# Attention on the PE: split waits and matmul order for the logits and the weighted values

A Trainium2 kernel in raw Bass, reviewed for correctness before it was run.

## The reference

~~~python
import jax, jax.numpy as jnp
from jax import lax
import numpy as np
D_MODEL = 1024
BATCH = 1
SEQ = 1024
DEPTH = 2
N_A_LAYERS = DEPTH // 2
N_B_LAYERS = DEPTH - N_A_LAYERS
CHUNK = 128
SGU_WIDTH = D_MODEL
SGU_GROUPS = 8
SGU_GROUP_DIM = SGU_WIDTH // SGU_GROUPS
HEAD_DIM = 64
N_Q_HEADS = D_MODEL // HEAD_DIM
N_KV_HEADS = 4
Q_PER_KV = N_Q_HEADS // N_KV_HEADS
WINDOW = 128
BLOCK = WINDOW
D_FF = ((8 * D_MODEL // 3 + 255) // 256) * 256
CONV_WIDTH = 3
EPS = 1e-6
kernel_name = "yoco_gmlp_swa_sink_convffn"
def rms_norm(x, g):
    xf = x.astype(jnp.float32)
    y = xf * lax.rsqrt(jnp.mean(xf * xf, axis=-1, keepdims=True) + EPS)
    return (y * g.astype(jnp.float32)).astype(x.dtype)
def alibi_slopes(n_heads):
    h = jnp.arange(1, n_heads + 1, dtype=jnp.float32)
    return jnp.exp2(-8.0 * h / n_heads)
def causal_depthwise_conv(h, w, b):
    c = h.shape[-1]
    y = lax.conv_general_dilated(
        h, w[:, None, :].astype(h.dtype), window_strides=(1,),
        padding=[(CONV_WIDTH - 1, 0)], dimension_numbers=("NWC", "WIO", "NWC"),
        feature_group_count=c)
    return y + b.astype(h.dtype)
def conv_ffn(x, g_norm, w_in, conv_w, conv_b, w_out):
    h = rms_norm(x, g_norm)
    hu = causal_depthwise_conv(h @ w_in, conv_w, conv_b)
    gate, up = jnp.split(hu, 2, axis=-1)
    return (jax.nn.silu(gate) * up) @ w_out
def chunked_sgu(x, g_norm, w_in, g_v, w_s, b_s, w_out):
    b, s, _ = x.shape
    nc = s // CHUNK
    h = rms_norm(x, g_norm)
    z = jax.nn.gelu(h @ w_in, approximate=False)
    u, v = jnp.split(z, 2, axis=-1)
    v = rms_norm(v, g_v).reshape(b, nc, CHUNK, SGU_GROUPS, SGU_GROUP_DIM)
    tril = jnp.tril(jnp.ones((CHUNK, CHUNK), dtype=bool))
    w_causal = jnp.where(tril[None], w_s, 0).astype(v.dtype)
    sv = jnp.einsum("gts,bnsgc->bntgc", w_causal, v) + b_s.T.astype(v.dtype)[None, None, :, :, None]
    y = u.reshape(b, nc, CHUNK, SGU_GROUPS, SGU_GROUP_DIM) * sv
    return y.reshape(b, s, SGU_WIDTH) @ w_out
def to_band(t):
    b, s, hk, hd = t.shape
    blk = t.reshape(b, s // BLOCK, BLOCK, hk, hd)
    prev = jnp.pad(blk[:, :-1], ((0, 0), (1, 0), (0, 0), (0, 0), (0, 0)))
    return jnp.concatenate([prev, blk], axis=2)
def shared_kv(x, g_kv, w_kv, g_k):
    b, s, _ = x.shape
    kv = rms_norm(x, g_kv) @ w_kv
    k, v = jnp.split(kv, 2, axis=-1)
    k = rms_norm(k.reshape(b, s, N_KV_HEADS, HEAD_DIM), g_k)
    v = v.reshape(b, s, N_KV_HEADS, HEAD_DIM)
    return to_band(k), to_band(v)
def swa_sink_attention(x, k_band, v_band, g_norm, w_q, g_q, sinks, w_o):
    b, s, _ = x.shape
    nb = s // BLOCK
    q = (rms_norm(x, g_norm) @ w_q).reshape(b, s, N_Q_HEADS, HEAD_DIM)
    q = rms_norm(q, g_q).reshape(b, nb, BLOCK, N_KV_HEADS, Q_PER_KV, HEAD_DIM)
    logits = jnp.einsum("bntkgd,bnskd->bnkgts", q, k_band).astype(jnp.float32)
    logits = logits * (HEAD_DIM ** -0.5)
    t_idx = jnp.arange(BLOCK)[:, None]
    j_idx = jnp.arange(2 * BLOCK)[None, :]
    dist = t_idx + BLOCK - j_idx
    in_window = (dist >= 0) & (dist < WINDOW)
    first_blk = (jnp.arange(nb) == 0)[:, None, None] & (j_idx < BLOCK)[None]
    mask = in_window[None] & ~first_blk
    slopes = alibi_slopes(N_Q_HEADS).reshape(N_KV_HEADS, Q_PER_KV)
    bias = -slopes[:, :, None, None] * dist.astype(jnp.float32)[None, None]
    logits = jnp.where(mask[None, :, None, None], logits + bias[None, None], -jnp.inf)
    sink = sinks.astype(jnp.float32).reshape(N_KV_HEADS, Q_PER_KV)[None, None, :, :, None, None]
    m = jnp.maximum(jnp.max(logits, axis=-1, keepdims=True), sink)
    p = jnp.exp(logits - m)
    denom = jnp.sum(p, axis=-1, keepdims=True) + jnp.exp(sink - m)
    p = (p / denom).astype(v_band.dtype)
    o = jnp.einsum("bnkgts,bnskd->bntkgd", p, v_band).reshape(b, s, N_Q_HEADS * HEAD_DIM)
    return o @ w_o
def setup_inputs(seed: int = 0) -> dict:
    key = jax.random.key(seed)
    ks = jax.random.split(key, 20)
    def nrm(k, shape, scale):
        return jax.random.normal(k, shape, jnp.float32) * scale
    def gain(k, shape):
        return 1.0 + 0.1 * jax.random.normal(k, shape, jnp.float32)
    qd = N_Q_HEADS * HEAD_DIM
    return {
        "x": nrm(ks[0], (BATCH, SEQ, D_MODEL), 1.0),
        "a_norm": gain(ks[1], (N_A_LAYERS, D_MODEL)),
        "a_w_in": nrm(ks[2], (N_A_LAYERS, D_MODEL, 2 * SGU_WIDTH), D_MODEL ** -0.5),
        "a_v_norm": gain(ks[3], (N_A_LAYERS, SGU_WIDTH)),
        "a_w_s": nrm(ks[4], (N_A_LAYERS, SGU_GROUPS, CHUNK, CHUNK), CHUNK ** -0.5),
        "a_b_s": gain(ks[5], (N_A_LAYERS, SGU_GROUPS, CHUNK)),
        "a_w_out": nrm(ks[6], (N_A_LAYERS, SGU_WIDTH, D_MODEL), SGU_WIDTH ** -0.5),
        "f_norm": gain(ks[7], (DEPTH, D_MODEL)),
        "f_w_in": nrm(ks[8], (DEPTH, D_MODEL, 2 * D_FF), D_MODEL ** -0.5),
        "f_conv_w": nrm(ks[9], (DEPTH, CONV_WIDTH, 2 * D_FF), CONV_WIDTH ** -0.5),
        "f_conv_b": nrm(ks[10], (DEPTH, 2 * D_FF), 0.02),
        "f_w_out": nrm(ks[11], (DEPTH, D_FF, D_MODEL), D_FF ** -0.5),
        "kv_norm": gain(ks[12], (D_MODEL,)),
        "w_kv": nrm(ks[13], (D_MODEL, 2 * N_KV_HEADS * HEAD_DIM), D_MODEL ** -0.5),
        "k_norm": gain(ks[14], (HEAD_DIM,)),
        "b_norm": gain(ks[15], (N_B_LAYERS, D_MODEL)),
        "b_w_q": nrm(ks[16], (N_B_LAYERS, D_MODEL, qd), D_MODEL ** -0.5),
        "b_q_norm": gain(ks[17], (N_B_LAYERS, HEAD_DIM)),
        "b_sinks": nrm(ks[18], (N_B_LAYERS, N_Q_HEADS), 1.0),
        "b_w_o": nrm(ks[19], (N_B_LAYERS, qd, D_MODEL), qd ** -0.5),
    }
def reference(x, a_norm, a_w_in, a_v_norm, a_w_s, a_b_s, a_w_out,
              f_norm, f_w_in, f_conv_w, f_conv_b, f_w_out,
              kv_norm, w_kv, k_norm,
              b_norm, b_w_q, b_q_norm, b_sinks, b_w_o):
    k_band = None
    v_band = None
    for layer in range(DEPTH):
        if layer < N_A_LAYERS:
            i = layer
            x = x + chunked_sgu(x, a_norm[i], a_w_in[i], a_v_norm[i], a_w_s[i], a_b_s[i], a_w_out[i])
        else:
            j = layer - N_A_LAYERS
            x = x + swa_sink_attention(x, k_band, v_band, b_norm[j], b_w_q[j], b_q_norm[j],
                                       b_sinks[j], b_w_o[j])
        x = x + conv_ffn(x, f_norm[layer], f_w_in[layer], f_conv_w[layer], f_conv_b[layer],
                         f_w_out[layer])
        if layer == N_A_LAYERS - 1:
            k_band, v_band = shared_kv(x, kv_norm, w_kv, k_norm)
    return x
_drawn_inputs = setup_inputs
def setup_inputs(seed=0):
    import zlib
    import numpy as np
    out = dict(_drawn_inputs(seed))
    spreads = {}
    factors = {'f_conv_b': 3.245, 'k_norm': 3.597, 'b_norm': 3.514, 'b_q_norm': 3.514, 'b_sinks': 8.0}
    for name, (base, spread) in spreads.items():
        noise = np.random.default_rng([zlib.crc32(name.encode()), seed]).standard_normal(out[name].shape)
        drawn = base * np.exp(spread * noise) if base else spread * noise
        out[name] = __import__('jax').numpy.asarray(drawn.astype(out[name].dtype))
    for name, factor in factors.items():
        out[name] = (out[name] * factor).astype(out[name].dtype)
    return out
~~~

## The kernel before

This version passed the check below.

Parts that the change does not touch are left out, as marked.

~~~python
from contextlib import ExitStack
import concourse.bass as bass
from concourse import mybir
P = 128
D = 1024
T = 1024
KT = D // P
NCH = T // P
HALF = T // 2
HD = 64
NKV = 4
QPK = 4
FF = 2816
FT = FF // P
PAIRS = FT // 2
HB = 1024
RING = 2
EPS = 1e-6
MASKED = 1e30
ALU = mybir.AluOpType
ACT = mybir.ActivationFunctionType
F32 = mybir.dt.float32
F32R = mybir.dt.float32r
AX_X = mybir.AxisListType.X
COL_A_NORM = 0
COL_F_NORM = COL_A_NORM + KT
COL_KV_NORM = COL_F_NORM + 2 * KT
COL_B_NORM = COL_KV_NORM + KT
COL_A_V = COL_B_NORM + KT
COL_QG = COL_A_V + KT
COL_KG = COL_QG + 1
COL_SINK = COL_KG + 1
COL_CONV = COL_SINK + 16
N_PARAM = COL_CONV + 2 * 4 * 2 * FT
R_BANK = ((6, 7), (2, 5), (6, 7), (2, 5))
SPREAD_AT = {0: 0, 1: 2, 3: 4}
LOADS_BEFORE_KV = 4 * KT // 2
ADDED = (0, 14, 30, 44)
OUTS_A = 2 * KT
COLS_A = D // 512
COLS_ALL = (D + 2 * NKV * HD + D) // 512
TILES_A = KT // 2
BANKS_A = OUTS_A // 2
BANKS_B = BANKS_A + NKV * KT
ARENA = 212800
SUB = 4 * P
FIRST = ((0, 0, 1), (0, 1, 2), (0, 2, 4), (1, 0, 2), (1, 2, 4))
FIRST_AT = {0: 1, 1: 2, 4: 3}
RING_F = 7
LEAD = 5
QUADS = 2 * PAIRS
STEPS = 7 * PAIRS
PLAIN_W = 8
PLAIN_P = 16
FW_IN = PLAIN_W + 7 * (QUADS - 2)
FW = FW_IN + STEPS
PROD_IN = PLAIN_P + 7 * (QUADS - 2)
PROD_F = PROD_IN + STEPS
COPIES = 8 + 2 * (QUADS - 2)
ADDS = 5 * (QUADS - 2)
LOADS_F = QUADS // 2
B11, B21, T1, T4, B22, T2, T3, B12 = range(8)
SUMS = ("S1", "S2", "S3", "S4")
RAW = {"A11": 0, "A12": 1, "A22": 3}
PRODUCTS = {"P1": ("A11", B11, 0, True), "P6": ("S2", T2, 1, True), "P2": ("A12", B21, 0, False),
            "P7": ("S3", T3, 1, False), "P5": ("S1", T1, 2, True), "P4": ("A22", T4, 1, False),
            "P3": ("S4", B22, 2, False)}
ORDER = ("P1", "P6", "P2", "P7", "P5", "P4", "P3")
STEADY = [(q, p) for q in range(2) for p in ORDER]
PLAIN_BANK = (((0, 1), (6, 7)), ((3, 4), (2, 1)))
PLAIN_AT = {(0, 0, 0): 1, (0, 1, 0): 2, (1, 0, 0): 3, (1, 1, 0): 4, (0, 0, 1): 5, (0, 1, 1): 6, (1, 0, 1): 7, (1, 1, 1): 8}
TOKENS_BESIDE = ((), (), (0,), (1,), (2,), (3,), (4, 5), (6, 7))
TAIL = 6 * PAIRS
BANKS_U, BANKS_V = (0, 1, 6, 7), (2, 3, 4, 5)
A12, A11, A21, A22 = range(4)
DIRECT = 10
LG_FIRST = 6
V_SLOTS = ((0, 1), (2, 3), (4, 5), (6,), (7,))
OUT_STEPS = ("P2", "P1", "P5", "P6", "P4", "P7", "P3")
OUT_DIRECT = {0: (0, A12), 1: (PAIRS, A11), 4: (2 * PAIRS, A22)}
OUT_SUMMED = {2: 32, 3: 48, 6: 64}
OUT_TARGETS = (((0, 0, 1),), ((0, 0, 1),), ((1, 0, -1), (1, 4, 1)), ((1, 0, 1),), ((0, 4, 1),),
               ((0, 4, -1), (1, 4, -1)), ((1, 0, 1),))
OUT_ADDS = [(s, d, half, first + d, sign) for s in range(7) for d in range(4) for half, first, sign in OUT_TARGETS[s]]
TOKEN_GROUPS = ((0, 4), (4, 8), (8, PAIRS))
PRIOR = (9, 10, 13, 11, 12, 15, 16)
# ... lines 87 to 105 left out
class Count:
    def __init__(self, start=0):
        self.start, self.n, self.i, self.stride, self.first = start, 0, None, 0, 0
    def add(self, k=1):
        self.n += k
        return self.now()
    def now(self, off=0):
        v = self.start + self.n + off
        return v if self.i is None else self.i * self.stride + v
# ... lines 115 to 123 left out
def build(nc, x_t, w_av, w_au, w_ao, w_f_in, w_f_out, w_kv, w_q, w_o, w_s, b_s, params, c_dram, x_dram, out_t):
    ctx = ExitStack()
    with ctx:
        def sem(name):
            return ctx.enter_context(nc.semaphore(name))
        start = (nc.sbuf_base + 31) // 32 * 32
        plan = [0]
        ctx.enter_context(nc.sbuf_tensor("arena", [P, ARENA // 4], F32))
# ... lines 132 to 229 left out
        banks = ctx.enter_context(nc.psum_tensor("banks", [P, 8, HALF], F32))
# ... lines 231 to 365 left out
        def _(sp):
# ... lines 367 to 374 left out
            def x_load(half, *ks):
                tok = slice(half * HALF, (half + 1) * HALF)
                for k in ks:
                    to = gains_landed if half == 0 and k == 0 else x_landed[half][k // 2]
                    sp.dma_start(xT[:, half, k, :], x_t[k * P:(k + 1) * P, tok]).then_inc(to, 16)
            def first_piece(p):
                slot, k0, k1 = FIRST[p]
# ... lines 382 to 431 left out
            def ffn(layer):
                w0, d0 = FW * layer - 6, FT * layer
                w2, p2 = FW * layer + FW_IN, PROD_F * layer + PROD_IN
                def store(i, r):
                    done = i * 2 + (d0 + 2 - r)
                    to = c_dram[bass.ds(i * 2 + (d0 + r), 1), :, :].rearrange("a p t -> (a p) t")
                    sp.wait_ge(c_done, done)
                    sp.dma_start(to, y_row(1, r)).then_inc(c_stored[r], 16)
                c0, f0 = STEPS * layer, 36 * layer
                def direct(m):
# ... lines 442 to 554 left out
        def _(pool):
# ... lines 556 to 593 left out
            def out_sums(layer):
                p2, w2 = PROD_F * layer + PROD_IN, FW * layer + FW_IN
                sums, s3s = 64 * layer, 32 * layer
                def block(g, b):
                    k0, k1 = TOKEN_GROUPS[g]
                    return w_f_out[layer * PAIRS + k0:layer * PAIRS + k1, :, b * SUB:(b + 1) * SUB].rearrange("k p c -> p k c")
                def tiles(to, g):
                    k0, k1 = TOKEN_GROUPS[g]
                    return to[:, k0:k1, :]
# ... lines 603 to 633 left out
            nc.gpsimd.iota(dist[:, :, :], pattern=[[-P, 2], [-1, P]], base=P, channel_multiplier=1,
                           allow_small_or_imprecise_dtypes=True).then_inc(consts_done, 1)
            pool.wait_ge(consts_done, 4)
            nc.gpsimd.affine_select(out=dist[:, 0, :], in_=dist[:, 0, :], compare_op=ALU.is_gt, fill=MASKED,
# ... lines 638 to 651 left out
            blk, vds = Count(), Count()
            def q_lower(j, n, off):
                pool.wait_ge(q2_hi_done, blk.now(off))
                nc.gpsimd.tensor_tensor(q2[:, :, 1, :],
                                        q_sb[:, bass.ds(j, 1), n, :].rearrange("p a (h d) -> p (a h) d", d=HD),
                                        q2[:, :, 0, :].bitcast(F32), ALU.subtract).then_inc(q2_ready, 1)
            def v_lower(j, part):
                t = slice(4 * part, 4 * part + 4)
                pool.wait_ge(vd_hi_done, vds.add())
                nc.gpsimd.tensor_tensor(vd_lo[:, t, :, :], twice(vv_sb[:, t, bass.ds(j * HD, HD)]),
                                        vd_hi[:, t, :, :].bitcast(F32), ALU.subtract).then_inc(vd_ready, 1)
            def split(slot):
                pool.wait_ge(w_hi_done[slot], use[slot].add())
                nc.gpsimd.tensor_tensor(w_lo[:, slot, :], w_raw[:, slot, :], w_hi[:, slot, :].bitcast(F32),
                                        ALU.subtract).then_inc(w_ready[slot], 1)
            def probabilities(block, n):
# ... lines 668 to 670 left out
                nc.gpsimd.tensor_tensor(p, p, small[:, 4 + n % 2, 16:20].unsqueeze(2)
                                        .broadcast_to([P, QPK, P * (2 - b0)]), ALU.mult).then_inc(p_done, 1)
            def core(j):
                for n in range(NCH):
# ... lines 675 to 700 left out
        def _(act):
# ... lines 702 to 884 left out
            def ffn(layer, norm):
# ... lines 886 to 888 left out
                conv = COL_CONV + layer * 8 * FT
                def upper(i, n, second=False):
                    q, p = STEADY[n % 14]
                    source = PRODUCTS[p][0]
# ... lines 893 to 905 left out
                def copy(i, q, r, product):
                    act.wait_ge(prod_full, product)
                    act.wait_ge(taps_done, i * 4 + (k0 + 2 * q - 2 - r))
                    nc.scalar.activation(z_part(q, r, 0), banks[:, 3 * q, :], ACT.Copy).then_inc(z_copied, 1)
                def tap(i, q, r, plain=False):
                    if plain:
                        act.wait_ge(z_copied, COPIES * layer + PLAIN_AT[q, r, 1])
# ... lines 913 to 924 left out
                def silu(i, r):
                    act.wait_ge(taps_done, i * 4 + (k0 + 2 - r))
                    nc.scalar.activation(y_row(0, r), y_row(0, r), ACT.Silu).then_inc(silu_done, 1)
                def body(i, more=True, second=False):
                    for q in range(2):
                        n = 7 * q
# ... lines 931 to 1050 left out
                with act.Fori(2, PAIRS - 1) as i:
                    body(i)
                body(PAIRS - 1, False)
                out_phase()
            ffn(0, 1)
# ... lines 1056 to 1089 left out
            blk = Count()
            grp = Count()
            o_outs = Count(BANKS_A)
            def q_copy(off, bank=6):
                act.wait_ge(qT_full, blk.now(off))
                nc.scalar.activation(qT[:, :, :].rearrange("p h t -> p (h t)"), flat(bank, 1),
                                     ACT.Copy).then_inc(qT_done, 1)
            def p_upper(m, off=0):
                st = slice(1 if m == 0 else 0, 2)
                act.wait_ge(pT_full, blk.now(off - 1))
                nc.scalar.activation(pT_hi[:, m % 2, st, :], banks[:, 2 + st.start:4, :],
                                     ACT.Copy).then_inc(pT_hi_done, 1)
            def o_upper(m, off=0):
                act.wait_ge(o_full, blk.now(off - 2))
                o_ps = banks[:, 7, :].rearrange("p (m e t) -> p m e t", m=2, e=2)
                for e in range(2):
                    last = nc.scalar.activation(o_hi[m // 4][e * HD:(e + 1) * HD, :, m % 4 * P:(m % 4 + 1) * P],
                                                o_ps[e * HD:(e + 1) * HD, :, e, :], ACT.Copy)
                last.then_inc(o_hi_done, 1)
            def v_upper(j, part):
                t = slice(4 * part, 4 * part + 4)
                nc.scalar.activation(vd_hi[:, t, :, :], twice(vv_sb[:, t, bass.ds(j * HD, HD)]),
                                     ACT.Copy).then_inc(vd_hi_done, 1)
            def keys_upper(bank=0):
                act.wait_ge(kT_full, grp.add())
                nc.scalar.activation(kT_hi[:, :], flat(bank, 2), ACT.Copy,
                                     scale=small[:, 5, 0:1]).then_inc(kT_hi_done, 1)
            def biases(j):
                for h in range(QPK):
                    last = nc.scalar.activation(bias_j[j % 2][:, h, :, :], dist[:, :, :], ACT.Copy,
                                                scale=slopes[:, j * QPK + h:j * QPK + h + 1])
                last.then_inc(bias_done, 1)
            def core(j):
                for n in range(NCH):
# ... lines 1124 to 1131 left out
                    b0 = 1 if n == 0 else 0
                    for h in range(QPK):
                        nc.scalar.activation(lg_of(block)[:, n % 2, h, b0:2, :], lg_of(block)[:, n % 2, h, b0:2, :], ACT.Exp,
                                             bias=small[:, 6, h:h + 1], scale=-1.0, accum_out=small[:, 7, h:h + 1])
# ... lines 1136 to 1224 left out
        def _(dve):
# ... lines 1226 to 1289 left out
            def first_lower(p):
                slot, k0, k1 = FIRST[p]
                c = slice(k0 * 256, k1 * 256)
                if k1 == 4:
                    dve.wait_ge(w_hi_done[slot], use[slot].add())
# ... lines 1295 to 1452 left out
            def ffn(layer, norm, beside, ending):
                w0, p0, e0, m0 = FW * layer - 6, PROD_F * layer + 2, ADDS * layer - 10, COPIES * layer + 4
                d0, k0 = FT * layer, 2 * QUADS * layer
                w2, p2 = FW * layer + FW_IN, PROD_F * layer + PROD_IN
                conv = COL_CONV + layer * 8 * FT
# ... lines 1458 to 1462 left out
                aside = nrm[:, 2, 0:HALF]
                def u2(i, q, end, to=None):
                    dve.wait_ge(prod_full, end)
                    dve.wait_ge(z_copied, i * 4 + (m0 + 2 * q + 1))
                    nc.vector.tensor_tensor(z_part(q, 0, 1) if to is None else to, banks[:, 3 * q + 1, :], z_part(q, 1, 0),
                                            ALU.subtract).then_inc(z_added, 1)
                def u3(i, q, end):
# ... lines 1470 to 1477 left out
                def c21(i, q, end):
                    dve.wait_ge(prod_full, end)
                    nc.vector.tensor_tensor(z_part(q, 1, 0), banks[:, 3 * q + 1, :], z_part(q, 1, 0),
                                            ALU.subtract).then_inc(z_added, 1)
                def c12(i, q, end, part=None):
                    dve.wait_ge(prod_full, end)
                    nc.vector.tensor_tensor(z_part(q, 0, 1), banks[:, 3 * q + 2, :],
                                            z_part(q, 0, 1) if part is None else part,
                                            ALU.subtract).then_inc(z_added, 1)
                def tap_1(i, q, r):
                    dve.wait_ge(tap_first, i * 4 + (k0 + 2 * q + 2 - r))
                    y, z = y_row(q, r), z_row(q, r)
                    link(nc.vector.scalar_tensor_tensor(
# ... lines 1491 to 1499 left out
                def product(i, r):
                    dve.wait_ge(silu_done, i * 2 + (d0 + 2 - r))
                    dve.wait_ge(taps_done, i * 4 + (k0 + 4 - r))
                    nc.vector.tensor_tensor(y_row(1, r), y_row(1, r), y_row(0, r), ALU.mult).then_inc(c_done, 1)
                def second_quads():
# ... lines 1505 to 1524 left out
                    tap_2(0, 1, 0)
                    dve.wait_ge(taps_done, k0 + 4)
                    u2(1, 1, end_1 + 2)
                    lower(1, 11)
# ... lines 1529 to 1540 left out
                    for n in (16, 17, 18):
                        lower(1, n)
                def body(i, more=True, early=False):
                    for q in range(2):
                        n = 7 * q
# ... lines 1546 to 1687 left out
                second_quads()
                body(2, True, True)
                loop(3, PAIRS - 4, [(steps, 4)], body)
                body(PAIRS - 1, False)
                out_phase()
                ending()
# ... lines 1694 to 1713 left out
            def head_norm(s, dst):
# ... lines 1715 to 1725 left out
                nc.vector.tensor_tensor(dst, flat(4 * s, 4).rearrange("p (h d) -> p h d", d=HD),
                                        small[:, 2, :].unsqueeze(2).broadcast_to([P, NCH * QPK, HD]),
                                        ALU.mult).then_inc(cols_free[s], 1)
            def by_token(row):
# ... lines 1730 to 1741 left out
            head_norm(0, k_sb[:, :, :].rearrange("p n (h d) -> p (n h) d", d=HD))
            blk, grp = Count(), Count()
            negm, sink_arg = small[:, 6, 0:4], small[:, 6, 4:8]
            sinks_down = small[:, 0, 2 * NCH:2 * NCH + NKV * QPK]
            link(nc.vector.tensor_scalar(sinks_down, par[:, COL_SINK:COL_SINK + NKV * QPK], -1.0, None, ALU.mult))
            nc.vector.scalar_tensor_tensor(out=small[:, 5, 0:1], in0=par[:, COL_QG:COL_QG + 1],
                                           scalar=-float(HD) ** -0.5, in1=par[:, COL_KG:COL_KG + 1],
# ... lines 1749 to 1754 left out
            sums, sink_exp = small[:, 7, 0:4], small[:, 7, 4:8]
            def p_lower(m, off=0):
                st = slice(1 if m == 0 else 0, 2)
                dve.wait_ge(pT_hi_done, blk.now(off - 1))
                nc.vector.tensor_tensor(pT_lo[:, m % 2, st, :], banks[:, 2 + st.start:4, :],
                                        pT_hi[:, m % 2, st, :].bitcast(F32), ALU.subtract).then_inc(pT_ready, 1)
            def o_lower(m, off=0):
                dve.wait_ge(o_hi_done, blk.now(off - 2))
                o_ps = banks[:, 7, :].rearrange("p (m e t) -> p m e t", m=2, e=2)
                for e in range(2):
                    part = slice(e * HD, (e + 1) * HD)
                    t = slice(m % 4 * P, (m % 4 + 1) * P)
                    last = nc.vector.tensor_tensor(o_lo[m // 4][part, :, t], o_ps[part, :, e, :],
                                                   o_hi[m // 4][part, :, t].bitcast(F32), ALU.subtract)
                last.then_inc(o_ready, 1)
            def add_step_outs(n, which=(0, 1)):
# ... lines 1771 to 1773 left out
            def keys_lower(bank=0):
                dve.wait_ge(kT_hi_done, grp.add())
                nc.vector.scalar_tensor_tensor(out=kT_lo[:, :], in0=flat(bank, 2), scalar=small[:, 5, 0:1],
                                               in1=kT_hi[:, :].bitcast(F32), op0=ALU.mult,
                                               op1=ALU.subtract).then_inc(kT_ready, 1)
            def values(half):
                n = slice(4 * half, 4 * half + 4)
# ... lines 1781 to 1784 left out
            def core(j):
                sinks = par[:, COL_SINK + j * QPK:COL_SINK + (j + 1) * QPK]
                dve.wait_ge(bias_done, grp.now())
                for n in range(NCH):
                    block, more = NCH * j + n, j + 1 < NKV
# ... lines 1790 to 1793 left out
                    nc.vector.memset(small[:, 4, 28:29], 0.0)
                    for h in range(QPK):
                        last = nc.vector.tensor_tensor_reduce(
                            lg_of(block)[:, n % 2, h, b0:2, :].rearrange("p b s -> p (b s)"),
                            banks[:, h // 2, h % 2 * 256:h % 2 * 256 + P * (2 - b0)],
                            bias_j[j % 2][:, h, b0:2, :].rearrange("p b s -> p (b s)"),
                            1.0, sinks_down[:, j * QPK + h:j * QPK + h + 1], ALU.add, ALU.min, negm[:, h:h + 1])
                    last.then_inc(lg_done, 1)
                    dve.wait_ge(lg_done, blk.now(1))
# ... lines 1803 to 1871 left out
            ffn(1, 3, nothing, nothing)
        @block.tensor
        def _(pe):
            use = [Count() for _ in range(RING)]
# ... lines 1876 to 1882 left out
            def mean(norm, half, added):
                pe.wait_ge(sq_added, added)
                for t in range(4):
                    mm = nc.tensor.matmul(banks[:, R_BANK[norm][half], t:t + 1], acc[:, half, t * P:(t + 1) * P],
                                          ones[:, 0:1], start=True, stop=True)
                mm.then_inc(ms_full, 1)
            def spread(norm, half):
                pe.wait_ge(diag_done, SPREAD_AT[norm] + half + 1)
                nc.tensor.matmul(banks[:, R_BANK[norm][half], :], ones[:, :], acc[:, half, :], start=True,
                                 stop=True).then_inc(r_full, 1)
            def h_wait(norm, half, k):
                pe.wait_ge(h_ready[k % 2], 8 * norm_at(norm) + 4 * half + k // 2 + 1)
            def three(out, w_h, w_l, m_h, m_l, start, stop, **kw):
                nc.tensor.matmul(out, w_h, m_h, start=start, stop=False, **kw)
                nc.tensor.matmul(out, w_h, m_l, start=False, stop=False, **kw)
                return nc.tensor.matmul(out, w_l, m_h, start=False, stop=stop, **kw)
            cols = [Count(1), Count(1)]
            def h_tile(h, k, n):
                if isinstance(h, list):
                    return h[n // 4][:, k, n % 4 * P:(n % 4 + 1) * P]
                return h[:, k, n * P:(n + 1) * P]
            def columns(s, h_hi, h_lo, norm=None, beside={}, pieces=False):
                pe.wait_ge(cols_free[s], cols[s].now())
                def piece(n, k):
                    bank, c0, kh, k4 = 4 * s + n // 2, n % 2 * 256, k // 4, k % 4
                    return three(banks[:, bank, c0:c0 + 256], h_tile(h_hi, k, n), h_tile(h_lo, k, n),
                                 w_hi[:, kh, k4 * 256:(k4 + 1) * 256], w_lo[:, kh, k4 * 256:(k4 + 1) * 256],
                                 k == 0 and n % 2 == 0, k == KT - 1, skip_group_check=True)
                for half in range(2):
                    for kh in range(2):
# ... lines 1913 to 1944 left out
            def rows_half(slot, s, half, h_hi, h_lo, signal=None):
                tok = slice(half * HALF, (half + 1) * HALF)
                for k in range(KT):
                    mm = three(banks[:, 2 * s + half, :], w_hi[:, slot, k * P:(k + 1) * P],
                               w_lo[:, slot, k * P:(k + 1) * P], h_hi[:, k, tok], h_lo[:, k, tok],
                               k == 0, k == KT - 1)
# ... lines 1951 to 1963 left out
            def out_bank(b, pieces):
                if outs[b].some():
                    pe.wait_ge(out_free[b], outs[b].now())
                for n, (w_h, w_l, m_h, m_l) in enumerate(pieces):
                    mm = three(banks[:, 4 + b, :], w_h, w_l, m_h, m_l, n == 0, n == len(pieces) - 1)
                mm.then_inc(out_full[b], 1)
                outs[b].add()
# ... lines 1971 to 1974 left out
            pe.wait_ge(ones_done, 1)
            columns(0, h_hi_a, h_lo_a, 0, {(1, 5): lambda: mean(0, 0, 7)}, True)
            def spreads_0():
                spread(0, 0)
# ... lines 1979 to 1984 left out
            def mix(g):
# ... lines 1986 to 1989 left out
                for n in range(NCH):
                    to = banks[:, 4 + n // 2, n % 2 * 256:(n % 2 + 1) * 256]
                    nc.tensor.matmul(to, vn_hi[:, n, :], w, start=True, stop=False)
                    mm = nc.tensor.matmul(to, vn_lo[:, n, :], w, start=False, stop=True)
                mm.then_inc(mix_full, 1)
                g_n.add()
# ... lines 1996 to 2008 left out
            def o_step(s, half, k):
                tok = slice(half * HALF, (half + 1) * HALF)
                mm = three(banks[:, 4 + s, :], w_hi[:, s, k * P:(k + 1) * P], w_lo[:, s, k * P:(k + 1) * P],
                           h_hi_a[:, k, tok], h_lo_a[:, k, tok], k == 0, k == KT - 1)
                if k == KT - 1:
                    mm.then_inc(out_full[s], 1)
            def o_tile(s, half, first=False):
                pe.wait_ge(w_ready[s], use[s].add())
                pe.wait_ge(out_free[s], outs[s].now())
# ... lines 2018 to 2040 left out
            loop(1, 3, o_counts, lambda i: o_body(0))
            o_tile(0, 1, True)
            mean(1, 0, ADDED[1] + 8)
            o_tile(1, 1)
            spread(1, 0)
            loop(5, 3, o_counts, lambda i: o_body(1))
            def ffn(layer, norm):
# ... lines 2048 to 2050 left out
                def plain(q, half, kh):
# ... lines 2052 to 2054 left out
                    for k in range(4):
                        pe.wait_ge(t_ready, r0 + operand_at(t, k))
                        for r in range(2):
                            b, f = 4 * q + 2 * kh + r, slice(k * P, (k + 1) * P)
                            mm = three(banks[:, PLAIN_BANK[q][half][r], :], plain_hi[b][:, f], plain_lo[b][:, f],
                                       t_hi[t][:, k, :], t_lo[t][:, k, :], kh == 0 and k == 0, kh == 1 and k == 3)
                            if k == 3:
# ... lines 2062 to 2073 left out
                plain(1, 1, 1)
                def part(n, q, p, k):
                    t, bank, start = PRODUCTS[p][1:]
                    f = slice(k * P, (k + 1) * P)
                    return three(banks[:, 3 * q + bank, :], fw_hi[n % RING_F][:, f], fw_lo[n % RING_F][:, f],
                                 t_hi[t][:, k, :], t_lo[t][:, k, :], start and k == 0, k == 3,
                                 skip_group_check=True)
                def operands(i, n):
                    pe.wait_ge(fw_ready, i * 14 + (w0 + n + 1))
                evicted = {(0, "P1"): (0, 0, 0), (0, "P6"): (1, 1, 1), (0, "P5"): (1, 0, 1),
                           (1, "P1"): (1, 0, 0), (1, "P6"): (1, 1, 0)}
                for n in range(14):
# ... lines 2086 to 2095 left out
                    for k in range(4):
                        if q == 0:
                            pe.wait_ge(t_ready, r0 + operand_at(PRODUCTS[p][1], k))
                        mm = part(n, q, p, k)
                    mm.then_inc(prod_full, 1)
                def body(i):
                    for n in range(14):
# ... lines 2103 to 2118 left out
                        for k in range(4):
                            mm = part(n, q, p, k)
                        mm.then_inc(prod_full, 1)
                with pe.Fori(2, PAIRS) as i:
                    body(i)
                c0, a0 = STEPS * layer, 36 * layer
                def out_step(n):
# ... lines 2126 to 2135 left out
                    for d in range(4):
                        if s >= 2 and k == 0:
                            pe.wait_ge(f_added, a0 + added(s - 2, d))
                        f = slice(d * P, (d + 1) * P)
                        mm = three(banks[:, (BANKS_U, BANKS_V)[s % 2][d], :], hi[:, f], lo[:, f],
                                   tok_hi[n % 3], tok_lo[n % 3], k == 0 and s not in (3, 5), k == PAIRS - 1,
                                   skip_group_check=True)
                        if k == PAIRS - 1 and d < 3:
                            mm.then_inc(f_full, 1)
                    mm.then_inc(prod_full, 1)
                for n in range(STEPS):
                    out_step(n)
            ffn(0, 1)
            pe.wait_ge(f_added, added(6, 1))
            columns(0, h_hi_b, h_lo_b, 2, {(1, 3): lambda: mean(2, 0, ADDED[2] + 7),
                                           (1, 5): lambda: mean(2, 1, ADDED[2] + 14)})
            pe.wait_ge(rec_done, 2 * 2 + 2)
            blk, grp = Count(), Count()
            def keys_first():
                pe.wait_ge(consts_done, 2)
                pe.wait_ge(cols_free[1], cols[1].now())
                keys_transpose(4)
            def v_slot(half, slot):
                kh, n = slot // 4, 4 * half + slot % 4
                to = banks[:, 6 - 2 * half + slot % 4 // 2, n % 2 * 256:(n % 2 + 1) * 256]
                for k in range(4 * kh, 4 * kh + 4):
                    w = slice(k % 4 * 256, (k % 4 + 1) * 256)
                    mm = three(to, h_tile(h_hi_b, k, n), h_tile(h_lo_b, k, n), w_hi[:, kh, w], w_lo[:, kh, w],
                               k == 0 and n % 2 == 0, k == KT - 1, skip_group_check=True)
                if half and slot == 3:
                    mm.then_inc(cols_half, 1)
                elif slot == 7:
                    mm.then_inc(cols_full[1], 1)
            def q_transpose(off, bank=6):
                pe.wait_ge(q2_ready, blk.now(off))
                for h in range(QPK):
                    mm = nc.tensor.transpose(banks[:, bank, h * P:(h + 1) * P],
                                             q2[:, h, :, :].rearrange("p a d -> p (a d)").bitcast(F32),
                                             ident[:, :])
                mm.then_inc(qT_full, 1)
            def logits(n, off):
                pe.wait_ge(qT_done, blk.now(off))
                if n:
                    pe.wait_ge(lg_done, blk.now(off - 1))
                k0 = max(n - 1, 0) * P
                for h in range(QPK):
                    to = banks[:, h // 2, h % 2 * 256:(h % 2 + 1) * 256]
                    nc.tensor.matmul(to, qT[:, h, :], kT_hi[:, k0:k0 + 256], start=True, stop=False)
                    mm = nc.tensor.matmul(to, qT[:, h, :], kT_lo[:, k0:k0 + 256], start=False, stop=True)
                mm.then_inc(lg_full, 1)
            def weighted(m, off=0, wait_o=True):
                pe.wait_ge(pT_ready, blk.now(off - 1))
                if wait_o:
                    pe.wait_ge(o_ready, blk.now(off - 2))
                if m in (0, 4):
                    pe.wait_ge(vd_ready, grp.now() * 2 - (1 if m == 0 else 0))
                keys = (1,) if m == 0 else (0, 1)
                for b in keys:
                    v = m - 1 + b
                    mm = three(banks[:, 7, :], vd_hi[:, v, :, :].rearrange("p a d -> p (a d)"),
                               vd_lo[:, v, :, :].rearrange("p a d -> p (a d)"),
                               pT_hi[:, m % 2, b, :], pT_lo[:, m % 2, b, :], b == keys[0], b == 1)
                mm.then_inc(o_full, 1)
            def p_transpose(block, m, prior=True):
                pe.wait_ge(p_done, blk.now())
                if prior:
                    pe.wait_ge(pT_ready, blk.now(-1))
                for b in ((1,) if m == 0 else (0, 1)):
                    for h in range(QPK):
                        mm = nc.tensor.transpose(banks[:, 2 + b, h * P:(h + 1) * P],
                                                 lg_of(block)[:, m % 2, h, b, :], ident[:, :])
                mm.then_inc(pT_full, 1)
            def attn_out(half, dt):
                pair_out(dt % 2, dt // 4, dt % 4, o_hi[half], o_lo[half])
            def step_out(n, which):
                half, dt = step_outs(n)[which]
                if which == 0:
                    if n == 1 or n == 7:
                        slot = 1 if n == 1 else 0
                        pe.wait_ge(w_ready[slot], use[slot].add())
                    if n == 3 or n == 7:
                        pe.wait_ge(o_ready, blk.now(-3))
                attn_out(half, dt)
            def keys_transpose(bank=0):
                pe.wait_ge(kdup_done, grp.add())
                for n in range(NCH):
                    mm = nc.tensor.transpose(banks[:, bank + n // 4, n % 4 * P:(n % 4 + 1) * P],
                                             kdup[:, n, :, :].rearrange("p a d -> p (a d)"), ident[:, :])
                mm.then_inc(kT_full, 1)
            def core(j):
                for n in range(NCH):
                    block, more = NCH * j + n, j + 1 < NKV
                    last = n == NCH - 1
                    if block == 1:
                        pe.wait_ge(cols_free[1], 1 + COLS_ALL)
                    if more or not last:
                        q_transpose(2, 2 if block == 0 else 6)
                    if block < len(V_SLOTS):
                        for slot in V_SLOTS[block]:
                            v_slot(1, slot)
                    if j == 0 and last:
                        pe.wait_ge(cols_free[1], 2 + COLS_ALL)
                    if j or last:
                        step_out(n, 0)
                        step_out(n, 1)
                    if last and more:
                        pe.wait_ge(lg_done, blk.now(1))
                        keys_transpose()
                    if j == 0 and not last:
                        logits(n + 1, 2)
                    if block:
                        p_transpose(block - 1, (n - 1) % NCH, block > 1)
                    if j and not last:
                        logits(n + 1, 2)
                    if block >= 2:
                        weighted((n - 2) % NCH, 0, block > 2)
                    if last and more:
                        pe.wait_ge(kT_ready, grp.now())
                        logits(0, 2)
                    blk.add()
            columns(1, h_hi_b, h_lo_b)
            columns(0, h_hi_b, h_lo_b)
            columns(1, h_hi_b, h_lo_b)
            columns(0, h_hi_b, h_lo_b, None, {(0, 4): keys_first})
            pe.wait_ge(cols_free[1], cols[1].now())
            for kh in range(2):
                pe.wait_ge(w_ready[kh], use[kh].add())
                for n in range(4):
                    v_slot(0, 4 * kh + n)
                    if (kh, n) == (1, 2):
                        pe.wait_ge(cols_free[0], cols[0].now())
                        q_transpose(1, 2)
            pe.wait_ge(kT_ready, grp.now())
            logits(0, 1)
            for j in range(NKV):
                core(j)
            step_out(0, 0)
            step_out(0, 1)
            p_transpose(NCH * NKV - 1, 7)
            weighted(6)
            blk.add()
            step_out(1, 0)
            step_out(1, 1)
            weighted(7)
            blk.add()
            step_out(2, 0)
            step_out(2, 1)
            pe.wait_ge(o_ready, blk.now(-2))
            for dt in range(KT):
                attn_out(1, dt)
                if dt == 3:
                    mean(3, 0, ADDED[3] + 7)
                if dt == 5:
                    spread(3, 0)
            ffn(1, 3)
def kernel(**inputs):
    import numpy as np
    import concourse.bacc as bacc
    from concourse.bass_utils import run_bass_kernel_spmd
    a = {k: np.asarray(v) for k, v in inputs.items()}
    def by_features(w):
        return w.reshape(KT, P, -1, P).transpose(2, 1, 0, 3).reshape(-1, P, HB)
    def by_columns(w):
        return w.reshape(2, 4, P, -1, 256).transpose(3, 0, 2, 1, 4).reshape(-1, P, HB)
    def by_inputs(w):
        return w.reshape(-1, 2, P, 2, 512).transpose(0, 3, 2, 1, 4).reshape(-1, P, HB)
    def by_quads(w):
        return w.reshape(2, 4, P, 2, PAIRS, 2, P).transpose(4, 3, 2, 5, 0, 1, 6).reshape(-1, P, 4 * SUB)
    def by_blocks(w):
        b = w.reshape(2, PAIRS, P, 2, 512)
        return np.stack([b[1, :, :, 0], b[0, :, :, 0], b[0, :, :, 1], b[1, :, :, 1]], 2).reshape(PAIRS, P, 4 * SUB)
    def per_tile(g):
        return g.reshape(-1, P).T
    conv = [per_tile(c) for layer in range(2) for c in (*a["f_conv_w"][layer], a["f_conv_b"][layer])]
    params = np.concatenate(
        [per_tile(a["a_norm"]), per_tile(a["f_norm"]), per_tile(a["kv_norm"]), per_tile(a["b_norm"]),
         per_tile(a["a_v_norm"]), np.tile(a["b_q_norm"].reshape(HD, 1), (2, 1)),
         np.tile(a["k_norm"].reshape(HD, 1), (2, 1)), np.tile(a["b_sinks"].reshape(1, -1), (P, 1)), *conv], 1)
# ... lines 2314 to 2327 left out
    }
    nc = bacc.Bacc("TRN2", target_bir_lowering=False, num_devices=1)
    feeds, args = {}, []
    for name, array in arrays.items():
        feeds[f"in_{name}"] = np.ascontiguousarray(array)
        args.append(nc.dram_tensor(f"in_{name}", array.shape, F32, kind="ExternalInput").ap())
    args.append(nc.dram_tensor("c_scratch", (2 * FT, P, T), F32).ap())
    args.append(nc.dram_tensor("x_scratch", (2, P, KT, HALF), F32).ap())
    args.append(nc.dram_tensor("out_t", (D, T), F32, kind="ExternalOutput").ap())
# ... lines 2337 to 2340 left out
~~~

## The change

Each fp32 product in the attention core is computed from upper and lower float32r parts, and the lower part is ready later than the upper. The change issues every matmul that needs only the upper part of the keys or the probabilities first, and waits for the lower part just before the matmuls that read it. For block 0 of each key group the wait on `kT_ready` moves from the caller into `logits`, after four upper products guarded by `kT_hi_done`. The two heads that share a PSUM bank now keep their groups open together, so only the first of them sets `start`.

~~~diff
--- before.py
+++ after.py
@@ -2177,25 +2177,37 @@
                 pe.wait_ge(qT_done, blk.now(off))
                 if n:
                     pe.wait_ge(lg_done, blk.now(off - 1))
                 k0 = max(n - 1, 0) * P
+                if n == 0:
+                    pe.wait_ge(kT_hi_done, grp.now())
+                to = [banks[:, h // 2, h % 2 * 256:(h % 2 + 1) * 256] for h in range(QPK)]
                 for h in range(QPK):
-                    to = banks[:, h // 2, h % 2 * 256:(h % 2 + 1) * 256]
-                    nc.tensor.matmul(to, qT[:, h, :], kT_hi[:, k0:k0 + 256], start=True, stop=False)
-                    mm = nc.tensor.matmul(to, qT[:, h, :], kT_lo[:, k0:k0 + 256], start=False, stop=True)
+                    nc.tensor.matmul(to[h], qT[:, h, :], kT_hi[:, k0:k0 + 256], start=h % 2 == 0, stop=False,
+                                     skip_group_check=True)
+                if n == 0:
+                    pe.wait_ge(kT_ready, grp.now())
+                for h in range(QPK):
+                    mm = nc.tensor.matmul(to[h], qT[:, h, :], kT_lo[:, k0:k0 + 256], start=False, stop=True,
+                                          skip_group_check=True)
                 mm.then_inc(lg_full, 1)
             def weighted(m, off=0, wait_o=True):
-                pe.wait_ge(pT_ready, blk.now(off - 1))
+                pe.wait_ge(pT_hi_done, blk.now(off - 1))
                 if wait_o:
                     pe.wait_ge(o_ready, blk.now(off - 2))
                 if m in (0, 4):
                     pe.wait_ge(vd_ready, grp.now() * 2 - (1 if m == 0 else 0))
                 keys = (1,) if m == 0 else (0, 1)
+                def v_of(part, b):
+                    return part[:, m - 1 + b, :, :].rearrange("p a d -> p (a d)")
                 for b in keys:
-                    v = m - 1 + b
-                    mm = three(banks[:, 7, :], vd_hi[:, v, :, :].rearrange("p a d -> p (a d)"),
-                               vd_lo[:, v, :, :].rearrange("p a d -> p (a d)"),
-                               pT_hi[:, m % 2, b, :], pT_lo[:, m % 2, b, :], b == keys[0], b == 1)
+                    nc.tensor.matmul(banks[:, 7, :], v_of(vd_hi, b), pT_hi[:, m % 2, b, :], start=b == keys[0],
+                                     stop=False)
+                    nc.tensor.matmul(banks[:, 7, :], v_of(vd_lo, b), pT_hi[:, m % 2, b, :], start=False, stop=False)
+                pe.wait_ge(pT_ready, blk.now(off - 1))
+                for b in keys:
+                    mm = nc.tensor.matmul(banks[:, 7, :], v_of(vd_hi, b), pT_lo[:, m % 2, b, :], start=False,
+                                          stop=b == 1)
                 mm.then_inc(o_full, 1)
             def p_transpose(block, m, prior=True):
                 pe.wait_ge(p_done, blk.now())
                 if prior:
@@ -2249,9 +2261,8 @@
                         logits(n + 1, 2)
                     if block >= 2:
                         weighted((n - 2) % NCH, 0, block > 2)
                     if last and more:
-                        pe.wait_ge(kT_ready, grp.now())
                         logits(0, 2)
                     blk.add()
             columns(1, h_hi_b, h_lo_b)
             columns(0, h_hi_b, h_lo_b)
@@ -2264,9 +2275,8 @@
                     v_slot(0, 4 * kh + n)
                     if (kh, n) == (1, 2):
                         pe.wait_ge(cols_free[0], cols[0].now())
                         q_transpose(1, 2)
-            pe.wait_ge(kT_ready, grp.now())
             logits(0, 1)
             for j in range(NKV):
                 core(j)
             step_out(0, 0)
~~~

## The check

The check is the build for the chip, then a run in the instruction-level simulator with its race detector on. The run must end, and the outputs must be finite and agree with the reference within bounds. The ways it can end:

A. it passes
B. a data race: two accesses to the same memory (SBUF, PSUM or DRAM) that nothing orders, a PSUM bank conflict among them
C. a semaphore race: a wait that different increments can meet, or an increment or clear that is not ordered with a wait and can change what the wait sees
D. deadlock or hang: instructions wait on each other for ever, whether the build finds the cycle, the simulator stops, or the run times out
E. NaN or inf turns up in an output or on the way
F. wrong values: finite, but they differ from the reference by more than the check allows
G. a read of memory that was never written or still holds another tile's data, or an access out of bounds
H. the build refuses the kernel: no space, an operand or instruction that the hardware rules do not allow, or a check of the builder such as low-precision accumulation
I. the chip stops the program with an error

## The review, before the run

**1. Banks 0 and 1 at a change of key group (least trust).** At `n == 7` with `more`, the PE runs `keys_transpose()` with its default `bank=0`. Its target `banks[:, bank + n // 4, ...]` fills banks 0 and 1 with the next group's transposed keys.

Two engines then read those banks in turn. ACT `keys_upper` reads `flat(bank, 2)` and increments `kT_hi_done`. DVE `keys_lower` waits for that and reads the same `flat(bank, 2)` as `in0`, then increments `kT_ready`.

`logits(0, 2)` writes `banks[:, h // 2, ...]`, which is also banks 0 and 1. The old caller waited on `kT_ready`, so that wait did two jobs: it said `kT_lo` was written, and it said DVE had finished with the banks. Now the four upper matmuls wait only on `kT_hi_done`, which is exactly the event that releases `keys_lower`.

With j = 0: block is 7 and `keys_transpose` makes `grp` 2. `kT_hi_done >= 2` lets the PE overwrite bank 0 while DVE's second `keys_lower` may be reading it. The wait `kT_ready >= 2` follows only after all four writes. The same happens for j = 1 and j = 2.

Could another PE wait order this indirectly? Between the transpose and the logits the PE waits on these values:
- `p_done >= 7`, which needs block 6's probabilities.
- `pT_ready >= 6`, which needs `p_lower` of block 5.
- `o_ready >= 5`, which needs `o_lower` of block 4.
- `qT_done`, fed by a `q_transpose` issued before the keys.

The first three rest on older blocks, the last on work issued before the keys. `keys_lower` cannot start until after `lg_done` reaches 8, the PE transposes and the ACT copy. Only if the DVE lines not shown put `keys_lower` ahead of `p_lower` or `o_lower` in that trip would one of these waits cover it. The older work has its inputs ready sooner, so the opposite order is likelier.

If it is unordered, this is a PE write against a VectorE read of one bank and quadrant. The Trainium skill's PSUM page calls that a collision that hardware does not arbitrate. The race detector should report it before any comparison of values.

**2. First call, `logits(0, 1)`.** `keys_first` uses `keys_transpose(4)`, so the lower part is read from banks 4 and 5 while the logits write 0 and 1. The later `v_slot(1, …)` writes to banks 4 and 5 still come after the `kT_ready` wait inside `logits`. Safe.

**3. Written bits in `logits`.** Head 0 starts and clears bank 0. Head 1 with `start=False` finds its columns 256–511 clear and overwrites. Both lower products then add. Heads 2 and 3 do the same in bank 1. Setting `start` on the odd head as well would have cleared head 0's bits, and the code avoids that. `skip_group_check=True` matches the pattern in `columns`. Safe.

**4. `weighted`.** Bank 7 is still guarded by `o_ready >= block - 2`. At block 2, where that wait is skipped, the earlier `cols_free[1]` wait at block 1 frees the bank. `pT_hi_done >= block - 1` covers the upper reads, and `pT_ready` precedes the `pT_lo` reads. For m = 0 the only key is b = 1: start on its first product, stop on its last. In the core `p_transpose` already waits for the same `pT_ready` value, so the split gains little there but does no harm. Epilogue counts are 31 and 32. Safe.

**5. Reuse of `pT_hi` and `kT_hi`.** `p_upper` two blocks later waits for a PE transpose issued after `weighted`. `keys_transpose` waits for `lg_done` of the group's last block, so the old `kT` reads have ended. Safe.

**6. Semaphores.** The PE is an added waiter on `kT_hi_done` and `pT_hi_done`, each incremented in the code shown by one ACT helper. The values match the existing counters, and no new cycle of waits appears.

**7. Numerics and build.** In `weighted` the same three products are summed in another order. No new operand shape or dtype appears.

Chances: A 12%, B 82%, C 1%, D 1%, E 0.5%, F 2%, G 0.5%, H 1%, I 0%.

Forecast: B.

## The result

The version failed with a data race.

~~~text
PsumBankConflict: PSUM bank conflict (core 0): PE WRITE(banks) and the earlier DVE READ(banks) both use PSUM bank 0, partitions 0-31, and nothing orders them: the earlier instruction is DVE instruction #1076 and engine PE is only synchronized with DVE instructions through #1071. Two engines may not access one 2048-byte PSUM bank within the same 32-partition quadrant at the same time, reads included and whether or not their bytes overlap (here partitions 0-127 on DVE and 0-127 on PE): the bank is one single-ported RAM per partition and the hardware does not arbitrate. On trn2 the NEFF runs to completion and NRT reports TRAINIUM_NC_ERROR_TYPE_PSUM_COLLISION (NRT_EXEC_COMPLETED_WITH_ERR, code 1004), a colliding read can return corrupted data and a colliding Activation or DVE write is mostly dropped; measured for every pairing of a PE write, an Activation read or write and a DVE read or write in one block, clean across quadrants and across banks. Order the two with a semaphore wait, or put them on different banks. (neuron-cc's scheduler fences such pairs, in a pass concourse does not run; Tile serializes the accesses to each PSUM bank.)
Prior Instruction I-5982 : DVE TensorScalarPtr wait:S[kT_hi_done]>=2 out=[dt.float32r@kT_lo_128_set:[[1024, 128], [1, 1024]]] in=[dt.float32@banks_set:[[4096, 128], [1, 1024]], dt.float32@small_53_set+160:[[256, 128], [1, 1]], dt.float32@kT_hi_127_set:[[1024, 128], [1, 1024]]] op0=AluOpType.mult reverse0=False op1=AluOpType.subtract reverse1=False apply_transpose=False is_tensor_scalar_addr=False is_scalar_tensor_tensor=True is_tensor_tensor_scan=False negate_second_output=False  update:S[kT_ready]++1
Current Instruction I-12493 :  PE Matmult wait:S[kT_hi_done]>=2 out=[dt.float32@banks_set:[[4096, 128], [1, 256]]] in=[dt.float32r@kT_hi_127_set:[[1024, 128], [1, 256]], dt.float32r@qT_129_set:[[512, 128], [1, 128]]] start_tensor_calc=True stop_tensor_calc=False tile_size=(128, 128) tile_position=(0, 0) 
~~~

## The repair

A later version passed the same check. Against the failing version:

~~~diff
--- before.py
+++ after.py
@@ -2172,29 +2172,22 @@
                     mm = nc.tensor.transpose(banks[:, bank, h * P:(h + 1) * P],
                                              q2[:, h, :, :].rearrange("p a d -> p (a d)").bitcast(F32),
                                              ident[:, :])
                 mm.then_inc(qT_full, 1)
             def logits(n, off):
                 pe.wait_ge(qT_done, blk.now(off))
                 if n:
                     pe.wait_ge(lg_done, blk.now(off - 1))
                 k0 = max(n - 1, 0) * P
-                if n == 0:
-                    pe.wait_ge(kT_hi_done, grp.now())
-                to = [banks[:, h // 2, h % 2 * 256:(h % 2 + 1) * 256] for h in range(QPK)]
                 for h in range(QPK):
-                    nc.tensor.matmul(to[h], qT[:, h, :], kT_hi[:, k0:k0 + 256], start=h % 2 == 0, stop=False,
-                                     skip_group_check=True)
-                if n == 0:
-                    pe.wait_ge(kT_ready, grp.now())
-                for h in range(QPK):
-                    mm = nc.tensor.matmul(to[h], qT[:, h, :], kT_lo[:, k0:k0 + 256], start=False, stop=True,
-                                          skip_group_check=True)
+                    to = banks[:, h // 2, h % 2 * 256:(h % 2 + 1) * 256]
+                    nc.tensor.matmul(to, qT[:, h, :], kT_hi[:, k0:k0 + 256], start=True, stop=False)
+                    mm = nc.tensor.matmul(to, qT[:, h, :], kT_lo[:, k0:k0 + 256], start=False, stop=True)
                 mm.then_inc(lg_full, 1)
             def weighted(m, off=0, wait_o=True):
                 pe.wait_ge(pT_hi_done, blk.now(off - 1))
                 if wait_o:
                     pe.wait_ge(o_ready, blk.now(off - 2))
                 if m in (0, 4):
                     pe.wait_ge(vd_ready, grp.now() * 2 - (1 if m == 0 else 0))
                 keys = (1,) if m == 0 else (0, 1)
                 def v_of(part, b):
@@ -2256,32 +2249,34 @@
                     if j == 0 and not last:
                         logits(n + 1, 2)
                     if block:
                         p_transpose(block - 1, (n - 1) % NCH, block > 1)
                     if j and not last:
                         logits(n + 1, 2)
                     if block >= 2:
                         weighted((n - 2) % NCH, 0, block > 2)
                     if last and more:
+                        pe.wait_ge(kT_ready, grp.now())
                         logits(0, 2)
                     blk.add()
             columns(1, h_hi_b, h_lo_b)
             columns(0, h_hi_b, h_lo_b)
             columns(1, h_hi_b, h_lo_b)
             columns(0, h_hi_b, h_lo_b, None, {(0, 4): keys_first})
             pe.wait_ge(cols_free[1], cols[1].now())
             for kh in range(2):
                 pe.wait_ge(w_ready[kh], use[kh].add())
                 for n in range(4):
                     v_slot(0, 4 * kh + n)
                     if (kh, n) == (1, 2):
                         pe.wait_ge(cols_free[0], cols[0].now())
                         q_transpose(1, 2)
+            pe.wait_ge(kT_ready, grp.now())
             logits(0, 1)
             for j in range(NKV):
                 core(j)
             step_out(0, 0)
             step_out(0, 1)
             p_transpose(NCH * NKV - 1, 7)
             weighted(6)
             blk.add()
             step_out(1, 0)
~~~

## Which parts matter

Each of these was run through the same check:

- only the part of the repair at lines 2181 to 2191 (from `if n == 0:`) of the failing version: failed with a data race ("PsumBankConflict: PSUM bank conflict (core 0): Activation READ(banks) and the earlier PE WRITE(banks) both use PSUM bank 0, partitions 0-31, and nothing orders them: the earlier instruction is PE instruction #5857 and engine Activation is only synchronized with PE instructions through #5839. Two engines may not access one 2048-byte PSUM bank within the same 32-partition quadrant at the same time, reads included and whether or not their bytes overlap (here partitions 0-127 on PE and 0-127 on Activation): the bank is one single-ported RAM per partition and")
- only the part of the repair at lines 2265 to 2265 (from `logits(0, 2)`) of the failing version: passed the check
- only the part of the repair at lines 2279 to 2279 (from `logits(0, 1)`) of the failing version: failed with a data race, as before

## Why

**The fault.** For `n == 0`, `logits` now follows its `qT_done` wait with `pe.wait_ge(kT_hi_done, grp.now())`. Then it issues four products into `to[h]`, which are columns of banks 0 and 1, and only afterwards waits on `kT_ready`. The caller's `pe.wait_ge(kT_ready, grp.now())` before `logits(0, 2)` was deleted.

At a change of key group those banks are still in use. `keys_transpose()` has the default `bank=0` and puts the next group's transposed keys into banks 0 and 1. ACT `keys_upper` copies `flat(bank, 2)` to `kT_hi` and increments `kT_hi_done`. DVE `keys_lower` waits for that increment, reads the same `flat(bank, 2)` as `in0` and increments `kT_ready`.

The increment that starts the DVE read is therefore also the one that lets the PE overwrite the bank. The deleted wait had two meanings: `kT_lo` is written, and the bank has been read.

**The count.** On the PE, `keys_first` raises `grp` to 1. `keys_transpose()` in the last block of `core(0)` raises it to 2. Both instructions in the report carry `S[kT_hi_done]>=2`, so the conflict is at the change from group 0 to group 1.

The DVE one has `op0` mult and `op1` subtract, reads 1024 columns of `banks`, writes `kT_lo` and updates `kT_ready`: it is `keys_lower`. The PE one multiplies `qT` by `kT_hi` with `start_tensor_calc=True`: it is an upper product of `logits`. The PE had synchronised with DVE only through #1071, and the read is #1076. So no wait on older work covers it.

The matmul writes 256 columns that the DVE read also covers. It is thus a write over live data as well as two engines in one bank.

**What cures it.** The run with only line 2265 repaired passed. That part puts `pe.wait_ge(kT_ready, grp.now())` back before `logits(0, 2)`. It orders the two for real: `kT_ready` is incremented by `keys_lower` itself, and `keys_lower` runs after the ACT read because it waits on `kT_hi_done`. Every write of `logits` then follows both readers.

**What is not needed.** Restoring the wait before `logits(0, 1)` alone failed as before. That call's keys come from `keys_transpose(4)`, in banks 4 and 5, while the logits write 0 and 1.

Restoring only the body of `logits` also failed. That edit takes away the last waits on `kT_hi_done` and `kT_ready` there, and the callers have none. The report then names a PE write of bank 0 followed by an ACT read of it. This fits `logits` overwriting the keys before `keys_upper` has read them, though that message is cut before the instructions.

The regrouped order, the single `start` per bank and the `skip_group_check` flags were all present in the run that passed, so they are not at fault. The `weighted` split stays in the full repair, which passed too. With only line 2265 repaired, the two waits inside `logits` add nothing at group changes. At group changes the early start of the logits is then gone; for the first call the full repair drops the split of the two waits too.

**Not settled.** The report covers one conflict. The changes to groups 2 and 3 run the same code, but no report shows them. Sending the transposed keys to banks that the logits do not use, so as to keep the early start, is not run.

## On a chip

It can do harm on a chip: the Trainium skill's PSUM page says a TensorE write and a VectorE read of one bank and quadrant at the same time raise an error that leaves the run with status 1004, and the colliding read mostly returns wrong data. By the code, even a write that lands just before the read replaces the keys from which `kT_lo` is computed. How often the two would meet in time on a chip is not shown.

## The review in hindsight

The review was right. The deciding step was to ask what the deleted wait did besides guarding `kT_lo`: "so that wait did two jobs". It then saw that `kT_hi_done` "is exactly the event that releases `keys_lower`", and it counted the value 2 that both reported instructions carry.

It separated the two callers correctly: the first uses banks 4 and 5, the second banks 0 and 1. The runs of parts agree: the wait at the second call cures the fault, and the wait at the first does not.

It also looked for an indirect order through `p_done`, `pT_ready`, `o_ready` and `qT_done`. One small gap: that list omits the `pT_hi_done` wait that the change itself adds in `weighted`. That value also belongs to an older block, so the conclusion holds. The remaining doubt about the unseen DVE order was stated openly, and the report's #1071 against #1076 settles it.

## What to carry to other kernels

When a wait is moved later or split in two, list everything the old wait ordered: the data it announced and also the PSUM bank its producer had finished reading. If one increment both starts a reader of a bank and releases the next writer of it, that increment does not order those two; look for another wait that does. Work this out for each caller separately, since a default bank argument can make one call safe and another not.
